# A change to a kernel

A Trainium2 kernel in raw Bass. Each change is traced through the code before it is run; then its result is given, and at the end why.

## The inputs

From the reference program:

~~~python
D_MODEL = 1024
BATCH = 1
SEQ = 256
DEPTH = 2
MEM_LEN = 256
N_BRANCHES = 4
MIX_WIDTH = D_MODEL // N_BRANCHES
HEAD_DIM = 64
MIX_HEADS = MIX_WIDTH // HEAD_DIM
NSA_CMP_LEN = 32
NSA_CMP_STRIDE = 16
NSA_SLC_LEN = 64
NSA_TOP_N = 8
NSA_WINDOW = 512
Q_BLOCK = 128
FORCE_BONUS = 1e4
N_BUCKETS = 32
MAX_DISTANCE = 128
RET_CHUNK = 128
ROPE_BASE = 10000.0
RET_NORM_EPS = 1e-5
RWKV_DECAY_LORA = 32
RWKV_AAA_LORA = 32
RWKV_GATE_LORA = 64
RWKV_GN_EPS = 64e-5
RWKV_SIZES = (MIX_WIDTH, MIX_WIDTH, MIX_WIDTH, RWKV_DECAY_LORA, RWKV_AAA_LORA, RWKV_GATE_LORA)
RWKV_COLS = sum(RWKV_SIZES)
CONV_WIDTH = 3
XA_HEADS = 4
XA_HEAD_DIM = D_MODEL // XA_HEADS
D_FF = 4 * D_MODEL
IN_SIZES = (MIX_WIDTH, 6 * HEAD_DIM, 3 * MIX_HEADS, 4 * MIX_WIDTH, RWKV_COLS, 3 * MIX_WIDTH, N_BRANCHES * D_MODEL)
IN_COLS = sum(IN_SIZES)
RMS_EPS = 1e-6
NEG_INF = -1e30
DEPTH_2 = 1
D_MIX = D_MODEL
SB_HEAD_DIM = 64
D_SB = D_MIX // 2
SB_HEADS = D_SB // SB_HEAD_DIM
BLOCK_Q = 128
LRU_BLOCKS = 4
def setup_inputs(seed=0):
    out = dict(first_inputs(seed))
    for name, value in second_inputs(seed + 1).items():
        if name != "x":
            out[name + "_2"] = value
    return out
def setup_inputs(seed=0):
    import zlib
    import numpy as np
    out = dict(_drawn_inputs(seed))
    spreads = {}
    factors = {'nsa_cmp_pe': 4.692,
     'ret_norm_g': 5.121,
     'rwkv_w2': 3.081,
     'rwkv_a0': 2.768,
     'rwkv_k_k': 5.525,
     'rwkv_k_a': 4.495,
     'rwkv_ln_g': 5.468,
     'rwkv_ln_b': 5.367,
     'ln_xa_pre': 2.763,
     'ln_xa_post': 2.814,
     'ln_mlp_pre': 2.766,
     'ln_mlp_post': 2.922,
     'q_norm_g_2': 8.0,
     'k_norm_g_2': 6.375,
     'lru_conv_b_2': 6.573,
     'lru_wa_2': 2.692,
     'lru_ba_2': 22.869,
     'lru_bx_2': 8.0,
     'conf_dw_b_2': 5.305,
     'conf_ln_g_2': 4.628,
     'conf_ln_b_2': 64.0,
     'conf_pw_b_2': 6.47,
     'norm2_g_2': 4.125}
    for name, (base, spread) in spreads.items():
        noise = np.random.default_rng([zlib.crc32(name.encode()), seed]).standard_normal(out[name].shape)
        drawn = base * np.exp(spread * noise) if base else spread * noise
        out[name] = jnp.asarray(drawn.astype(out[name].dtype))
    for name, factor in factors.items():
        out[name] = (out[name] * factor).astype(out[name].dtype)
    return out
~~~

## The kernel

This version passes the check below. Parts that the changes do not touch are left out, as marked.

~~~python
import collections
import itertools
import math
from contextlib import ExitStack
import numpy as np
import concourse.bass as bass
from concourse import mybir
F32 = mybir.dt.float32
FR = mybir.dt.float32r
ALU = mybir.AluOpType
ACT = mybir.ActivationFunctionType
AX = mybir.AxisListType
MUL, ADD, SUB, MAX = ALU.mult, ALU.add, ALU.subtract, ALU.max
RING = 4
UNIT = 2048
ARENA = 17632
NEG = -1e30
LOOK = 2
MORE = 2
KEYS = 2
CAP = 64
class Cols:
    def __init__(self, items):
        self.at, self.n = {}, 0
# ... lines 25 to 36 left out
PAR2_COLS = Cols([("qg", 1), ("kg", 1), ("cw", 8), ("cb", 2),
                   ("wa", 256), ("wx", 256), ("ba", 2), ("bx", 2), ("lam", 2), ("db", 2),
                   ("lng", 2), ("lnb", 2), ("pw", 512), ("pb", 2), ("og", 8), ("rt", 288)])
# ... lines 40 to 63 left out
    put("iota", np.tile(np.arange(CAP, dtype=np.float32), (128, 1)))
# ... lines 65 to 67 left out
    half = 32
# ... lines 69 to 98 left out
    kc, vc, ks, vs, kw, vw = [list(range(256 + 64 * i, 320 + 64 * i)) for i in range(6)]
# ... lines 100 to 112 left out
    big, wide, half = [(8, 256)] * 2, [(4, 512)] * 2, [(2, 1024)] * 2
    out = []
    for _ in range(2):
# ... lines 116 to 126 left out
        self.sem, self.n = sem, 0
        self.way, self.at = "both", {"both": {}, "few": {}, "many": {}}
    def __call__(self, *name):
        self.n += 1
        self.at[self.way][name] = self.n
        return 1
    def mark(self, *name):
        self.at[self.way][name] = self.n
# ... lines 135 to 138 left out
    def then_inc(self, sem, n):
        return self
# ... lines 141 to 143 left out
    def wait_ge(self, sem, value):
        if value > self.seen.get(sem.name, 0):
            self.seen[sem.name] = value
            if self.e is not None:
                self.e.wait_ge(sem, value)
    def matmul(self, o, a, b, start, stop, skip_group_check=False):
        return Nothing() if self.e is None else self.e.matmul(o, a, b, start=start, stop=stop,
                                                              skip_group_check=skip_group_check)
    def transpose(self, o, a, ident):
        return Nothing() if self.e is None else self.e.transpose(o, a, ident)
    def activation(self, o, a, f, bias=0.0, scale=1.0, accum_out=None):
# ... lines 155 to 158 left out
        return self.e.activation(o, a, f, bias=bias, scale=scale, accum_out=accum_out)
    def tensor_tensor(self, o, a, b, op):
        return Nothing() if self.e is None else self.e.tensor_tensor(o, a, b, op)
# ... lines 162 to 168 left out
        return Nothing() if self.e is None else self.e.scalar_tensor_tensor(out=o, in0=a, scalar=s, in1=b,
                                                                            op0=op0, op1=op1)
# ... lines 171 to 180 left out
    def dma_start(self, o, a):
        return Nothing() if self.e is None else self.e.dma_start(o, a)
class Banks:
    def __init__(self):
        self.now = {"turn": list(range(8)), "had": {}}
# ... lines 186 to 190 left out
    def keep(self, name):
        b, before = self.take(name)
# ... lines 193 to 198 left out
class Layer:
    pass
def build(nc, W, CW, CS, CO, PR, PR2, GB, x_in, mem_in, out, scratch, bias_d, gate_d):
    ctx = ExitStack()
# ... lines 203 to 213 stand in the diff
        gn = sb("gn", 1024)
        with nc.sbuf_tensor("arena", [128, ARENA], F32) as arena:
            pass
        rounded = sb("rounded", ARENA, FR)
        psum = ctx.enter_context(nc.psum_tensor("psum", [128, 8, 512], F32))
        def sem(name):
# ... lines 220 to 226 stand in the diff
        s_gain, s_post, s_mem, s_par2, s_out = (sem(n) for n in ("gain_in", "post_in", "mem_in", "par2_in", "out_done"))
        P, A, V, G = Count(s_pe), Count(s_act), Count(s_dve), Count(s_pool)
        engines = (P, A, V, G)
        banks = collections.defaultdict(int)
        freed = {}
        def C(name):
            o, n = SHAPE_COLS.at[name]
            return cst[:, o:o + n]
# ... lines 235 to 246 left out
        Xv = X[:, :].rearrange("p (t d) -> p t d", t=2)
# ... lines 248 to 251 left out
        def half(b, q=None):
            v = psum[:, b, :].rearrange("p (q n) -> p q n", q=2)
            return v if q is None else v[:, q, :]
        def heads4(b):
            return psum[:, b, :].rearrange("p (h n) -> p h n", h=4)
        def flat(ap):
            return ap.rearrange("p a b -> p (a b)")
        def again(ap, c):
            return flat(ap)[:, 512 * c:512 * c + 512].rearrange("p (h n) -> p h n", h=4)
        ar = {"n": 0, "top": ARENA}
        def al(*dims, of=arena):
            n = int(np.prod(dims))
            o = ar["n"]
            ar["n"] += n
            assert ar["n"] <= ar["top"], (ar["n"], ar["top"])
            v = of[:, o:o + n]
            if len(dims) == 2:
                v = v.rearrange("p (a b) -> p a b", a=dims[0])
            if len(dims) == 3:
                v = v.rearrange("p (a b c) -> p a b c", a=dims[0], b=dims[1])
            return v
# ... lines 273 to 279 left out
        for l in range(2):
# ... lines 281 to 287 left out
            lower = ar["n"]
# ... lines 289 to 314 left out
            beside = ar["n"]
# ... lines 316 to 363 left out
        b2.st = [[al(2, 384) for _ in range(2)] for _ in range(3)]
        b2.rec = [al(2, 256) for _ in range(5)] + [al(2, 8), al(4)]
        b2.cnf = [al(2, 256), al(2, 256), al(1, 256)]
        b2.q = [b2.rec[3], b2.rec[4]]
# ... lines 368 to 394 stand in the diff
        n_units = len(units)
        u_moe = n_units - 192
        u_taps = u_moe - 8
        n_ring = u_moe + LOOK
        def slot_of(u):
            if u < n_ring + RING:
                return u % RING, u - RING
            if u < n_ring + RING + MORE:
                return RING + u - n_ring - RING, None
# ... lines 404 to 437 stand in the diff
                    of, n = freed[before]
                    pe.wait_ge(of.sem, n)
                banks[name] = b
                return b
            def mm(o, pairs, start=True, stop=True, skip=False):
                n = len(pairs)
                for i, (a, b) in enumerate(pairs):
                    ins = pe.matmul(o, a, b, start and i == 0, stop and i == n - 1, skip)
                return ins
# ... lines 447 to 453 left out
            def unit():
# ... lines 455 to 461 stand in the diff
                n = wh.shape[2] // 128
# ... lines 463 to 468 left out
            def proj_rows(rhs, *name):
                u, wh, wl = unit()
# ... lines 471 to 478 left out
            def norm(xn, *name):
                for t in range(2):
                    for j in range(2):
                        b = bank(*name, t, j)
                        pe.wait_ge(s_dve, V[(*name, "xn", t)])
# ... lines 484 to 487 left out
            def tok_out(lhs, *name, between=None):
# ... lines 489 to 491 left out
                for q in range(4):
                    u, wh, wl = unit()
# ... lines 494 to 502 left out
            def stats(src, *name):
                b = bank(*name)
                mm(psum[:, b, :], [(C("bones"), flat(src))]).then_inc(s_pe, P(*name))
# ... lines 506 to 521 left out
            for l in range(2):
# ... lines 523 to 792 left out
                acc = {(t, j): bank("mlpout", l, t, j, keep=True) for t in range(2) for j in range(2)}
# ... lines 794 to 796 left out
                def down(g):
                    for j in range(2):
                        u, wh, wl = unit()
                        pe.wait_ge(s_dve, V["hh", g, 2, l])
                        for t in range(2):
                            ts = slice(128 * t, 128 * t + 128)
                            ins = mm3(psum[:, acc[t, j], :], [((hh[g % 2][0][:, k, ts], hh[g % 2][1][:, k, ts]),
                                                              (wh[:, k, :], wl[:, k, :])) for k in range(4)],
                                      start=g == 0, stop=g == 7)
                            ins.then_inc(s_pe, P("mlpout", l, t, j))
                        P.mark("unit", u)
                    P.mark("down", g, l)
# ... lines 809 to 854 left out
            def group_norm(i, n, sqa):
                b = bank("gn", i)
                pe.wait_ge(s_dve, V["gnsq", i])
                mm(psum[:, b, 0:256], [(C("ones"), sqa[:, j, :]) for j in range(n)]).then_inc(s_pe, P("gn", i))
# ... lines 859 to 869 stand in the diff
                        ins = mm(half(banks["cu",], j), [(w[:, i, :], b2.zu[:, j, k:k + 256])], start=k == 0, stop=k == 30)
                ins.then_inc(s_pe, P("cu"))
                P.mark("unit", u)
            cu, ct1, _ = b2.cnf
# ... lines 874 to 933 left out
            pe.wait_ge(s_dve, V["n2"])
# ... lines 935 to 938 left out
            pe.wait_ge(s_dve, V["gw"])
            mm(psum[:, b, 0:32], [(C("s_lt_t"), mo.mk[:, 0, :])])
# ... lines 941 to 1024 stand in the diff
                def expert_in(e):
                    for nm in ("dg", "du"):
                        two = [unit() for _ in range(2)]
# ... lines 1028 to 1037 left out
                def expert_out(e):
                    for j in range(2):
                        u, wh, wl = unit()
# ... lines 1041 to 1050 left out
                for e in range(32):
                    if e < 31:
                        expert_in(e + 1)
# ... lines 1054 to 1062 stand in the diff
            def gone(*name):
                freed[name] = (A, A.n)
# ... lines 1065 to 1081 stand in the diff
                    act(n.rs[:, 2 + t:3 + t], n.rs[:, t:t + 1], ACT.Sqrt, *name, "rt", t, bias=C("eps6"), scale=1.0 / 1024)
            def norm_cut(dst, *name):
# ... lines 1084 to 1088 left out
            def post_add(name, l, rs, tmp):
                for j in range(2):
                    for t in range(2):
                        ac.wait_ge(s_pe, P[name, l, t, j])
                        act(tmp[:, 0:512], psum[:, banks[name, l, t, j], :], ACT.Square, name, "sq", t, j, l,
                            acc=rs[:, 2 * t + j:2 * t + j + 1])
# ... lines 1095 to 1101 left out
            ac.dma_start(par[:, :], PR).then_inc(s_par, 16)
            ac.dma_start(Xv, x_in.rearrange("b (t p) d -> p (b t) d", t=2)).then_inc(s_x, 16)
# ... lines 1104 to 1497 left out
            ac.wait_ge(s_dve, V["n2", "xn", 1])
# ... lines 1499 to 1506 left out
            def store(*name):
                ac.wait_ge(s_dve, V[name])
# ... lines 1509 to 1575 stand in the diff
                    for i in (0, 2):
# ... lines 1577 to 1592 left out
                    unit()
# ... lines 1594 to 1608 stand in the diff
                ve.tensor_copy(o, a).then_inc(s_dve, V(*name))
# ... lines 1610 to 1621 left out
            def gone(*name):
                freed[name] = (V, V.n)
            def lower(dst, src, *name):
                tt(dst[1], src, dst[0].bitcast(F32), SUB, *name)
# ... lines 1626 to 1640 stand in the diff
                    rec(n.rs[:, 2 + t:3 + t], n.rs[:, 2 + t:3 + t])
                    ve.wait_ge(s_gain, 16 * (gain_of["".join(map(str, name))] + 1))
                    stt(n.xn[:, t, :], src[:, t, :], n.rs[:, 2 + t:3 + t], gn[:, :], MUL, MUL, *name, "xn", t)
            def norm_cut(dst, *name, full=None):
                for t in range(2):
                    for j in range(2):
                        sl = (slice(None), slice(4 * j, 4 * j + 4), slice(128 * t, 128 * t + 128))
                        pv = heads4(banks[(*name, t, j)])
                        ve.wait_ge(s_act, A[(*name, "hi", t, j)])
# ... lines 1650 to 1653 left out
            def post_add(name, l, gb, n, rs, tmp):
# ... lines 1655 to 1659 left out
                for t in range(2):
                    for j in range(2):
                        js = slice(512 * j, 512 * j + 512)
# ... lines 1663 to 1665 left out
            def wide(ap, n):
# ... lines 1667 to 1671 left out
            for l in range(2):
# ... lines 1673 to 1675 left out
                if l == 0:
                    for h in range(4):
                        ve.wait_ge(s_pe, P["bias", h])
# ... lines 1679 to 2148 left out
            for t in range(2):
                for j in range(2):
                    js = slice(512 * j, 512 * j + 512)
# ... lines 2152 to 2160 left out
            lg, oh, l3, gw, oh1, mk_, posm = mo.lg, mo.oh, mo.l3, mo.gw, mo.oh1, mo.mk, mo.posm
# ... lines 2162 to 2192 left out
            ts(mo.flag, mo.flg[:, 0:1], CAP + 0.5, None, ALU.is_gt, None, "flag")
            tt(posm, psum[:, b, 0:64].rearrange("p (t n) -> p t n", t=2), mk_, MUL)
            tt(posm, posm, mk_, ADD)
# ... lines 2196 to 2252 stand in the diff
                    for i in (0, 2):
                        unit()
                        ve.wait_ge(s_act, A["dg", e, i])
                        stt(sg[:, i:i + 2, :], sg[:, i:i + 2, :], 1.0, half(banks["dg", e, i]), ADD, MUL)
# ... lines 2257 to 2264 left out
                def expert_out(e):
                    for j in range(2):
                        unit()
                        for t in range(2):
                            xs = Xv[:, t, 512 * j:512 * j + 512]
# ... lines 2270 to 2278 left out
        def pool(gp, branch):
            def gain(name):
                i = gain_of[name]
                gp.dma_start(gn[:, 0:1024], GB[rows[i]:rows[i] + 1, :].broadcast_to([128, 1024])).then_inc(s_gain, 16)
            def post(dst, i):
                gp.dma_start(dst[:, 0:1024], GB[i:i + 1, :].broadcast_to([128, 1024])).then_inc(s_post, 16)
            def gates(l):
                for n in range(16):
# ... lines 2287 to 2291 left out
                    gp.dma_start(gate_d[:, 512 * g:512 * g + 512], flat(layers[l].stg[n % 2])).then_inc(s_gate[n % 2], 16)
# ... lines 2293 to 2301 left out
            for l in range(2):
# ... lines 2303 to 2312 left out
                gp.dma_start(flat(L.cw), CW[l]).then_inc(s_cmp, 16)
# ... lines 2314 to 2320 left out
                gp.memset(flat(L.aPz), 0.0).then_inc(s_pool, G("aPz"))
                gp.memset(flat(L.rPz), 0.0).then_inc(s_pool, G("aPz0", l))
# ... lines 2323 to 2328 left out
                for m in range(4):
                    gp.dma_start(flat(L.Gt[:, 8 * m:8 * m + 8, :]), gate_d[:, 2048 * m:2048 * m + 2048]).then_inc(s_gin[m], 16)
                gp.dma_start(L.mem, mem_in.rearrange("b (t p) d -> p (b t) d", t=2)).then_inc(s_mem, 16)
                for m in BRANCHES[1:3]:
                    for jj in range(4):
                        js = slice(2 * jj, 2 * jj + 2)
                        gp.wait_ge(s_dve, V["merge", m, jj, l])
                        gp.wait_ge(s_pool, G.n)
                        gp.tensor_tensor(L.mg[:, js, :], L.mg[:, js, :], L.mt[:, js, :], ADD).then_inc(s_pool, G("sum", m, jj, l))
                gp.wait_ge(s_dve, V["mem", l, "xn", 1])
                gain(f"xa{l}")
                post(L.gb, 7 * l)
                gp.wait_ge(s_dve, V["xa", l, "xn", 1])
# ... lines 2342 to 2344 left out
                gp.wait_ge(s_dve, V["mlp", l, "xn", 1])
                gain("mix1" if l == 0 else "n1")
                gp.wait_ge(s_pe, P["mlp start", l])
                gp.wait_ge(s_act, A["mlp", l, "hi", 1, 1])
                gp.wait_ge(s_dve, V["mlp", l])
                if l:
                    gp.dma_start(par2, PR2).then_inc(s_par2, 16)
                post(L.gb2, 7 * l + 2)
# ... lines 2353 to 2370 stand in the diff
            branch(gp, (G,), few, many, ())
# ... lines 2372 to 2385 stand in the diff
            for u in range(1, n_ring + RING + MORE):
                if u == n_ring + RING:
                    sp.wait_ge(s_pe, P["b2 end"])
                    sp.wait_ge(s_act, A["ynorm", 0])
                    sp.wait_ge(s_dve, V["b2 end"])
# ... lines 2391 to 2423 left out
        for _ in range(2):
# ... lines 2425 to 2430 left out
        def _(eng):
            sync(Seq(eng), fork)
        @block.gpsimd
        def _(eng):
            pool(Seq(eng), fork)
        @block.scalar
        def _(eng):
            scalar(Seq(eng), fork)
        @block.tensor
        def _(eng):
            tensor(Seq(eng), fork)
        @block.vector
        def _(eng):
# ... lines 2444 to 2482 left out
    put("og", tiles(i["out_norm_g_2"][0], 8))
# ... lines 2484 to 2487 left out
    plan, parts = pieces(), []
# ... lines 2489 to 2560 left out
~~~

## The check

Each version is built for the chip and then run in the instruction-level simulator with its race detector on. The run must end, and the outputs must be finite and agree with the reference within bounds. A version can fail by a data race, a semaphore race, a deadlock, NaN or inf, wrong values, a read of memory that it has not written, or a refusal by the build. The simulator fills memory that was never written with NaN and refuses most reads of bytes that still belong to an earlier tile.

## Change 1, to the kernel above

~~~diff
--- before.py
+++ after.py
@@ -203,11 +203,15 @@
     with ctx:
         def sb(name, n, dt=F32):
             return ctx.enter_context(nc.sbuf_tensor(name, [128, n], dt))
-        ring = sb("ring", RING * UNIT)
+        with nc.sbuf_tensor("ring", [128, RING * UNIT], F32) as ring:
+            pass
+        ring_low = sb("ring_low", RING * UNIT, FR)
         cst = sb("cst", SHAPE_COLS.n)
         par = sb("par", PAR_COLS.n)
         X = sb("resid", 2048)
         hl = sb("hl", 3 * 4096, FR)
+        with nc.sbuf_tensor("ht_raw", [128, 4096], F32) as ht_raw:
+            pass
         ht = sb("ht", 4096, FR)
         ax = sb("ax", 4096, FR)
         hx = sb("hx", 1024, FR)
@@ -220,7 +224,7 @@
             return ctx.enter_context(nc.semaphore(name))
         s_pe, s_act, s_dve, s_pool = sem("tensor_done"), sem("scalar_done"), sem("vector_done"), sem("pool_done")
         s_const, s_par, s_x, s_once = sem("const_in"), sem("par_in"), sem("x_in"), sem("once_in")
-        s_w = [sem(f"weights_in{n}") for n in range(RING + MORE)]
+        s_w = [sem(f"weights_in{n}") for n in range(RING + 2 * MORE)]
         s_hank, s_bias, s_cmp, s_rope, s_decay = (sem(n) for n in ("hankel", "bias_in", "cmp_in", "rope_in", "decay_in"))
         s_gate = [sem(f"gate_out{n}") for n in range(2)]
         s_gin = [sem(f"gate_in{n}") for n in range(4)]
@@ -368,27 +372,35 @@
         b2.sq, b2.rb = b2.rec[1], b2.rec[2]
         ar["n"] = 0
         mo = Place()
-        slots = [ring[:, UNIT * n:UNIT * n + UNIT] for n in range(RING)] + [al(UNIT) for _ in range(MORE)]
+        slots = [ring[:, UNIT * n:UNIT * n + UNIT] for n in range(RING)]
+        lows = [ring_low[:, UNIT * n:UNIT * n + UNIT] for n in range(RING)]
+        for _ in range(MORE):
+            lows.append(rounded[:, ar["n"]:ar["n"] + UNIT])
+            slots.append(al(UNIT))
+        for n in range(MORE):
+            lows.append(ht[:, UNIT * n:UNIT * n + UNIT])
+            slots.append(ht_raw[:, UNIT * n:UNIT * n + UNIT])
         mo.dsg = arena[:, ar["n"]:ar["n"] + 1024].rearrange("p (k n) -> p k n", k=4)
         mo.XS = [al(2, 1024, of=rounded) for _ in range(2)]
-        third = rounded[:, ar["n"]:ar["n"] + 2048]
+        odd = [rounded[:, ar["n"]:ar["n"] + 2048]]
         mo.hf = al(8, 256)
-        out_of = rounded[:, ar["n"]:ar["n"] + 3072]
         mo.n2 = Place()
-        ye = al(3072)
-        mo.n2.xn, mo.n2.junk, mo.n2.rs = ye[:, 0:2048].rearrange("p (t d) -> p t d", t=2), ye[:, 2048:3072], al(8)
-        mo.YE = [tuple(out_of[:, 1024 * n + 512 * i:1024 * n + 512 * i + 512] for i in range(2)) for n in range(3)]
+        mo.YE = [rounded[:, ar["n"] + 1024 * i:ar["n"] + 1024 * i + 1024] for i in range(2)]
+        mo.n2.xn = al(2, 1024)
+        odd.append(rounded[:, ar["n"]:ar["n"] + 2048])
+        mo.n2.junk = al(2048)[:, 0:1024]
+        mo.n2.rs = al(8)
         mo.lg, mo.oh, mo.l3, mo.s4, mo.gw = al(2, 36), al(2, 4), al(2, 32), al(2, 16), al(2, 32)
         mo.oh1, mo.mk, mo.posm, mo.flg = al(2, 32), al(2, 32), al(2, 32), al(4)
         mo.flag = mo.flg[:, 1:2].bitcast(mybir.dt.int32)
-        mo.gs = al(4)
-        mo.gu, mo.sg = [al(512) for _ in range(3)], al(256)
+        mo.gs = al(32)
+        assert ar["n"] <= ARENA - PAR2_COLS.n
+        mo.gu, mo.sg, mo.hid = gn[:, 0:1024], par[:, 0:256], par[:, 256:512]
         ar["top"] = ARENA
-        mo.OH = [al(2, 256, of=rounded) for _ in range(2)]
-        mo.OG = [gn[:, 512 * g:512 * g + 512].rearrange("p (t n) -> p t n", t=2) for g in range(2)]
+        mo.OH = [al(2, 512, of=rounded) for _ in range(2)]
         mo.SE = [al(2, 128, of=rounded) for _ in range(3)]
-        pairs = [ax[:, 0:2048], ax[:, 2048:4096], third]
-        mo.XE = [x.rearrange("p (k e s t) -> p k e s t", k=8, e=2, s=2) for x in pairs]
+        mo.XE = [[ax[:, 0:2048], ax[:, 2048:4096]], odd]
+        mo.XE = [[x.rearrange("p (k n) -> p k n", k=4) for x in xs] for xs in mo.XE]
         mo.aT = [hx[:, 512 * g:512 * g + 512].rearrange("p (k s t) -> p k s t", k=4, s=2) for g in range(2)]
         units = [u for us in pieces() for u in us]
         at_w = list(itertools.accumulate([0] + [128 * k * w for k, w in units]))
@@ -404,34 +416,47 @@
             n, _ = slot_of(u - RING - MORE)
             return n, u - RING - MORE
         slot_at, slot_had, landed = {}, {}, {}
-        times = [0] * (RING + MORE)
-        for u in range(n_units):
-            slot_at[u], had = slot_of(u)
-            slot_had[u] = had if had is not None and had >= 0 else None
-            times[slot_at[u]] += 16
-            landed[u] = times[slot_at[u]]
+        for way in ("few", "many"):
+            times = [0] * len(slots)
+            for u in range(n_units):
+                n, had = slot_of(u)
+                m = u - n_ring - RING
+                if way == "few" and m >= MORE:
+                    n = (m + RING) % len(slots)
+                    n = n if n >= RING else (n_ring + n) % RING
+                    had = u - len(slots) if m >= 2 * MORE else None
+                times[n] += 16
+                slot_at[way, u], landed[way, u] = n, times[n]
+                slot_had[way, u] = had if had is not None and had >= 0 else None
+        def way():
+            return "few" if P.way == "few" else "many"
         hls = [hl[:, 4096 * i:4096 * i + 4096] for i in range(3)]
+        uppers = [hls[(u_moe + 2 + i) % 3][:, 2048 * j:2048 * j + 2048] for i in range(3) for j in range(2)]
         def whole(u):
             return u_taps <= u < u_taps + 4
-        def halves_of(u, wide):
-            if not wide or u < u_moe + LOOK:
-                before = u - 3
-                while whole(before):
-                    before -= 3
-                return hls[u % 3], before
-            turn = [hls[(u_moe + i) % 3] for i in range(3)] + [ht[:, :]]
-            at = u - u_moe
-            return turn[at % 4], (u - 3 if at == 2 else u - 4) if at != 3 else None
-        def parts(u, wide):
+        def before(u):
+            m = u - n_ring
+            if P.way == "few" and m >= 0:
+                return u_moe - 1 if m < 2 else u_moe if m < 4 else u_moe + 1 if m < 6 else u - 6
+            u -= 3
+            while whole(u):
+                u -= 3
+            return u
+        def parts(u):
             k, w = units[u]
-            s, _ = halves_of(u, wide)
-            n = k * w
-            return (s[:, 0:n].rearrange("p (k n) -> p k n", k=k), s[:, 2048:2048 + n].rearrange("p (k n) -> p k n", k=k))
+            if P.way == "few" and u >= n_ring:
+                hi, lo = uppers[(u - n_ring) % 6], lows[slot_at["few", u]]
+            else:
+                hi, lo = hls[u % 3][:, 0:2048], hls[u % 3][:, 2048:4096]
+            return tuple(x[:, 0:k * w].rearrange("p (k n) -> p k n", k=k) for x in (hi, lo))
+        def raw(u):
+            k, w = units[u]
+            return slots[slot_at[way(), u]][:, 0:k * w].rearrange("p (k n) -> p k n", k=k)
         rows = [GAINS.index(n) + 7 * l for l in range(2) for n in GAINS[3:]] + [14, 15]
         gain_of = {name: i for i, name in enumerate(["mix0", "mem0", "xa0", "mlp0", "mix1", "mem1", "xa1", "mlp1", "n1", "n2"])}
         def tensor(pe, branch):
             turn = Banks()
-            now = {"unit": 0, "wide": False}
+            now = {"unit": 0}
             def bank(*name, keep=False):
                 b, before = turn.keep(name) if keep else turn.take(name)
                 if before in freed:
@@ -455,7 +480,7 @@
                 u = now["unit"]
                 now["unit"] = u + 1
                 pe.wait_ge(s_dve, V["lo", u])
-                return u, *parts(u, now["wide"])
+                return u, *parts(u)
             def proj(rhs, *name):
                 u, wh, wl = unit()
                 b = bank(*name)
@@ -859,11 +884,11 @@
             def taps(n):
                 u = now["unit"]
                 now["unit"] = u + 1
-                pe.wait_ge(s_w[slot_at[u]], landed[u])
+                pe.wait_ge(s_w[slot_at["many", u]], landed["many", u])
                 if n == 0:
                     bank("cu", keep=True)
                     pe.wait_ge(s_dve, V["zu"])
-                w = slots[slot_at[u]].rearrange("p (k n) -> p k n", k=16)
+                w = raw(u)
                 for i in range(16):
                     j, k = divmod(16 * n + i, 31)
                     if j < 2:
@@ -941,84 +966,102 @@
             mm(psum[:, b, 32:64], [(C("ones"), mo.mk[:, 0, :]), (C("s_lt_t"), mo.mk[:, 1, :])])
             mm(psum[:, b, 64:96], [(C("ones"), mo.mk[:, 0, :]), (C("ones"), mo.mk[:, 1, :])]).then_inc(s_pe, P("counts"))
             def few():
-                now["wide"] = True
-                acc = {(t, j): bank("moe", t, j, keep=True) for t in range(2) for j in range(2)}
-                def gather(g, *ks):
-                    for k in ks:
-                        b = bank("gather", g, k)
-                        pe.wait_ge(s_dve, V["oh", g])
-                        pe.wait_ge(s_dve, V["xl"])
+                for n in range(8):
+                    bank("few", n, keep=True)
+                into, beside = 4, 6
+                acc = {(t, j): 2 * t + j for t in range(2) for j in range(2)}
+                def gather(g, i, b):
+                    pe.wait_ge(s_dve, V["oh", g])
+                    pe.wait_ge(s_dve, V["xl"])
+                    for k in (2 * i, 2 * i + 1):
                         for s in range(2):
-                            ins = mm(psum[:, b, 256 * s:256 * s + 256],
-                                     [(mo.XS[s][:, t, 128 * k:128 * k + 128], mo.OH[g % 2][:, t, :]) for t in range(2)])
-                        ins.then_inc(s_pe, P("gather", g, k))
+                            o = psum[:, b + k % 2, :].rearrange("p (e s n) -> p e s n", e=4, s=2)[:, :, s, :]
+                            for t in range(2):
+                                oh = mo.OH[g % 2][:, t, :].rearrange("p (e s n) -> p e s n", e=4, s=2)[:, :, 0, :]
+                                ins = pe.matmul(o, mo.XS[s][:, t, 128 * k:128 * k + 128], oh, t == 0, t == 1)
+                    ins.then_inc(s_pe, P("gather", g, i))
                 def place(e):
-                    b = bank("place", e)
-                    i = 128 * (e % 2)
-                    pe.wait_ge(s_pool, G["og", e // 2])
+                    g, i = divmod(e, 4)
+                    b = beside + 1
+                    pe.wait_ge(s_dve, V["oh", g])
                     for t in range(2):
-                        ins = pe.transpose(psum[:, b, 128 * t:128 * t + 128], mo.OG[e // 2 % 2][:, t, i:i + 128], C("ident"))
+                        ins = pe.transpose(psum[:, b, 128 * t:128 * t + 128],
+                                           mo.OH[g % 2][:, t, 128 * i:128 * i + 128].bitcast(F32), C("ident"))
+                    if i == 0:
+                        for n in range(4):
+                            ins = mm(psum[:, b, 256 + n:257 + n],
+                                     [(mo.OH[g % 2][:, t, 128 * n:128 * n + 128].bitcast(F32), mo.gw[:, t, e + n:e + n + 1])
+                                      for t in range(2)])
                     ins.then_inc(s_pe, P("place", e))
                 def gate_up(e, q):
-                    p, i = e // 2, e % 2
-                    b = bank("gu", e, q)
+                    g, i = divmod(e, 4)
                     for c in range(2):
                         u, wh, wl = unit()
-                        pe.wait_ge(s_act, A["x", p, 4 * c + 3])
+                        pe.wait_ge(s_act, A["x", g, 2 * c + 1])
                         for k in range(4):
-                            x = mo.XE[p % 3][:, 4 * c + k, i, :, :].rearrange("p s t -> p (s t)")
-                            pe.matmul(psum[:, b, :], x, wh[:, k, :], c == 0 and k == 0, False)
-                            ins = pe.matmul(psum[:, b, :], x, wl[:, k, :], False, c == 1 and k == 3)
+                            x = mo.XE[g % 2][c][:, k, 128 * i:128 * i + 128]
+                            pe.matmul(psum[:, into + q, :], x, wh[:, k, :], c == 0 and k == 0, False)
+                            ins = pe.matmul(psum[:, into + q, :], x, wl[:, k, :], False, c == 1 and k == 3)
                         ins.then_inc(s_pe, P("gu", e, q))
                         P.mark("unit", u)
                 def turn_(e):
-                    b = bank("turn", e)
-                    pe.wait_ge(s_act, A["gu", e, 1])
+                    pe.wait_ge(s_act, A["gu", e])
                     for q in range(2):
                         for k in range(4):
-                            ins = mm(half(b, q)[:, CAP * k:CAP * k + CAP],
-                                     [(mo.gu[(2 * e + q) % 3][:, 128 * k:128 * k + 128], C("fold"))])
+                            ins = mm(half(beside, q)[:, CAP * k:CAP * k + CAP],
+                                     [(mo.gu[:, 512 * q + 128 * k:512 * q + 128 * k + 128], C("fold"))])
                     ins.then_inc(s_pe, P("turn", e))
                 def down(e):
                     for j in range(2):
                         u, wh, wl = unit()
-                        b = bank("ye", e, j)
                         pe.wait_ge(s_dve, V["aT", e])
                         for k in range(4):
                             a = mo.aT[e % 2][:, k, :, :].rearrange("p s t -> p (s t)")
-                            pe.matmul(psum[:, b, :], a, wh[:, k, :], k == 0, False)
-                            ins = pe.matmul(psum[:, b, :], a, wl[:, k, :], False, k == 3)
-                        ins.then_inc(s_pe, P("ye", e, j))
+                            pe.matmul(psum[:, beside + j, :], a, wh[:, k, :], k == 0, False)
+                            ins = pe.matmul(psum[:, beside + j, :], a, wl[:, k, :], False, k == 3)
+                        ins.then_inc(s_pe, P("ye", e))
                         P.mark("unit", u)
                 def scatter(e):
-                    pe.wait_ge(s_dve, V["SE", e])
-                    for j in range(2):
-                        pe.wait_ge(s_dve, V["YE", e, j])
-                        for t in range(2):
+                    pe.wait_ge(s_act, A["SE", e])
+                    pe.wait_ge(s_dve, V["YE", e])
+                    for t in range(2):
+                        for j in range(2):
                             for s in range(2):
-                                ins = pe.matmul(psum[:, acc[t, j], :], mo.SE[e % 3][:, t, :], mo.YE[(2 * e + j) % 3][s],
+                                ins = pe.matmul(psum[:, acc[t, j], :], mo.SE[e % 3][:, t, :], mo.YE[s][:, 512 * j:512 * j + 512],
                                                 e == 0 and s == 0, e == 31 and s == 1)
-                            ins.then_inc(s_pe, P("moe", t, j))
-                        P.mark("scatter", e, j)
-                gather(0, *range(8))
+                        ins.then_inc(s_pe, P("moe", t))
+                    P.mark("scatter", e)
+                for i in range(4):
+                    if i >= 2:
+                        pe.wait_ge(s_act, A["x", 0, i - 2])
+                    gather(0, i, beside if i % 2 else into)
+                pe.wait_ge(s_act, A["x", 0, 3])
                 place(0)
+                pe.wait_ge(s_act, A["SE", 0])
+                gather(1, 0, beside)
                 gate_up(0, 0)
                 gate_up(0, 1)
                 for e in range(32):
-                    g = e // 4 + 1
+                    g, i = divmod(e + 5, 4)
                     if e < 31:
+                        pe.wait_ge(s_act, A["gu", e])
                         gate_up(e + 1, 0)
+                    if e:
+                        pe.wait_ge(s_dve, V["YE", e - 1])
+                    else:
+                        pe.wait_ge(s_act, A["x", 1, 0])
                     turn_(e)
                     if e < 31:
                         place(e + 1)
-                    if g < 8 and e % 4 in (1, 2):
-                        gather(g, *((0, 1) if e % 4 == 1 else (4, 5)))
-                    if e < 31:
                         gate_up(e + 1, 1)
-                    if g < 8 and e % 4 in (1, 2):
-                        gather(g, *((2, 3) if e % 4 == 1 else (6, 7)))
+                        pe.wait_ge(s_act, A["SE", e + 1])
+                        pe.wait_ge(s_dve, V["hid", e])
+                    if g < 8:
+                        gather(g, i, beside)
                     if e:
                         scatter(e - 1)
+                    if g < 8:
+                        pe.wait_ge(s_act, A["x", g, i])
                     down(e)
                 scatter(31)
             def many():
@@ -1054,9 +1097,10 @@
                     expert_out(e)
             branch(pe, (P,), few, many, (now, turn.now))
         def scalar(ac, branch):
-            now = {"unit": 0, "split": 0, "look": LOOK, "wide": False}
-            def act(o, a, f, *name, bias=0.0, scale=1.0, acc=None):
-                ac.wait_ge(s_act, A.n)
+            now = {"unit": 0, "split": 0}
+            def act(o, a, f, *name, bias=0.0, scale=1.0, acc=None, after=True):
+                if after:
+                    ac.wait_ge(s_act, A.n)
                 ac.activation(o, a, f, bias, scale, acc).then_inc(s_act, A(*name))
             def copy(o, a, *name):
                 act(o, a, ACT.Copy, *name)
@@ -1065,17 +1109,17 @@
             def unit():
                 u = now["unit"]
                 now["unit"] = u + 1
-                while now["split"] <= min(u + now["look"], n_units - 1):
-                    v = now["split"]
-                    now["split"] = v + 1
-                    if whole(v):
-                        continue
-                    s, before = halves_of(v, now["wide"])
-                    n = units[v][0] * units[v][1]
-                    ac.wait_ge(s_w[slot_at[v]], landed[v])
-                    if before is not None and before >= 0:
-                        ac.wait_ge(s_pe, P["unit", before])
-                    copy(s[:, 0:n], slots[slot_at[v]][:, 0:n], "hi", v)
+                while now["split"] <= min(u + LOOK, n_units - 1):
+                    upper()
+            def upper():
+                v = now["split"]
+                now["split"] = v + 1
+                if whole(v):
+                    return
+                ac.wait_ge(s_w[slot_at[way(), v]], landed[way(), v])
+                if before(v) >= 0:
+                    ac.wait_ge(s_pe, P["unit", before(v)])
+                act(parts(v)[0], raw(v), ACT.Copy, "hi", v, after=False)
             def norm(src, n, *name):
                 for t in range(2):
                     act(n.junk, src[:, t, :], ACT.Square, *name, "sq", t, acc=n.rs[:, t:t + 1])
@@ -1509,67 +1553,62 @@
                 ac.dma_start(out.rearrange("b (t p) d -> p (b t) d", t=2), Xv).then_inc(s_out, 16)
                 ac.wait_ge(s_out, 16)
             def few():
-                now["wide"], now["look"] = True, LOOK + 1
-                def gather(g, *ks):
-                    for k in ks:
-                        ac.wait_ge(s_pe, P["gather", g, k])
-                        for i in range(2):
-                            p = 2 * g + i
-                            if p >= 3:
-                                ac.wait_ge(s_pe, P["gu", 2 * p - 5, 1])
-                            copy(mo.XE[p % 3][:, k, :, :, :], psum[:, banks["gather", g, k], :].rearrange(
-                                "p (s e t) -> p e s t", s=2, e=4)[:, 2 * i:2 * i + 2, :, :], "x", p, k)
-                        gone("gather", g, k)
+                into, beside = 4, 6
+                def cut(n):
+                    for _ in range(n):
+                        if now["split"] < n_units:
+                            upper()
+                def pair(b):
+                    return flat(psum[:, b:b + 2, :])
+                def gather(g, i, b):
+                    ac.wait_ge(s_pe, P["gather", g, i])
+                    act(flat(mo.XE[g % 2][i // 2][:, 2 * (i % 2):2 * (i % 2) + 2, :]), pair(b), ACT.Copy, "x", g, i, after=False)
                 def place(e):
                     ac.wait_ge(s_pe, P["place", e])
-                    if e:
-                        ac.wait_ge(s_dve, V["aT", e - 1])
-                    act(mo.sg, psum[:, banks["place", e], 0:256], ACT.Copy, "gs", e, scale=2.0,
-                        acc=mo.gs[:, e % 4:e % 4 + 1])
-                def gate_up(e, q):
-                    n = 2 * e + q
-                    unit()
-                    unit()
-                    ac.wait_ge(s_pe, P["gu", e, q])
-                    if n >= 3:
-                        ac.wait_ge(s_pe, P["turn", (n - 3) // 2])
-                    act(mo.gu[n % 3], psum[:, banks["gu", e, q], :], ACT.Copy, "gu", e, q,
-                        scale=mo.gs[:, e % 4:e % 4 + 1] if q else 1.0)
-                    gone("gu", e, q)
+                    if e % 4 == 0:
+                        act(mo.gs[:, e:e + 4], psum[:, beside + 1, 256:260], ACT.Copy, "gs", e // 4, scale=2.0, after=False)
+                    act(flat(mo.SE[e % 3]), psum[:, beside + 1, 0:256], ACT.Copy, "SE", e, after=False)
+                def gate_up(e):
+                    ac.wait_ge(s_pe, P["gu", e, 1])
+                    act(mo.gu, pair(into), ACT.Copy, "gu", e, after=False)
                 def turn_(e):
                     ac.wait_ge(s_pe, P["turn", e])
-                    act(mo.sg, half(banks["turn", e], 0), ACT.Silu, "sg", e)
-                    ac.wait_ge(s_dve, V["sgu", e])
-                    if e >= 2:
-                        ac.wait_ge(s_pe, P["ye", e - 2, 1])
-                    copy(mo.aT[e % 2][:, :, 0, :], mo.sg.rearrange("p (k n) -> p k n", k=4), "aT", e)
+                    if e:
+                        ac.wait_ge(s_dve, V["hid", e - 1])
+                    act(mo.sg, half(beside, 0), ACT.Silu, "sg", e, after=False)
                 def down(e):
-                    for j in range(2):
-                        n = 2 * e + j
-                        unit()
-                        ac.wait_ge(s_pe, P["ye", e, j])
-                        if n >= 3:
-                            ac.wait_ge(s_pe, P["scatter", (n - 3) // 2, (n - 3) % 2])
-                        copy(mo.YE[n % 3][0], psum[:, banks["ye", e, j], :], "YE", e, j)
-                gather(0, *range(8))
+                    ac.wait_ge(s_pe, P["ye", e])
+                    if e:
+                        ac.wait_ge(s_pe, P["scatter", e - 1])
+                    ac.wait_ge(s_act, A["gs", e // 4])
+                    act(mo.YE[0], pair(beside), ACT.Copy, "YE", e, scale=mo.gs[:, e:e + 1], after=False)
+                for i in range(4):
+                    gather(0, i, beside if i % 2 else into)
+                cut(2)
                 place(0)
-                gate_up(0, 0)
-                gate_up(0, 1)
+                gather(1, 0, beside)
+                cut(2)
+                gate_up(0)
+                cut(2)
                 for e in range(32):
-                    g = e // 4 + 1
-                    if e < 31:
-                        gate_up(e + 1, 0)
+                    g, i = divmod(e + 5, 4)
+                    if e:
+                        down(e - 1)
+                    cut(2)
                     turn_(e)
                     if e < 31:
                         place(e + 1)
-                    if g < 8 and e % 4 in (1, 2):
-                        gather(g, *((0, 1) if e % 4 == 1 else (4, 5)))
+                    cut(2)
                     if e < 31:
-                        gate_up(e + 1, 1)
-                    if g < 8 and e % 4 in (1, 2):
-                        gather(g, *((2, 3) if e % 4 == 1 else (6, 7)))
-                    down(e)
-                store("few")
+                        gate_up(e + 1)
+                    if g < 8:
+                        gather(g, i, beside)
+                    cut(2)
+                down(31)
+                for t in range(2):
+                    ac.wait_ge(s_dve, V["few", t])
+                    ac.dma_start(out[0, 128 * t:128 * t + 128, :], Xv[:, t, :]).then_inc(s_out, 16)
+                ac.wait_ge(s_out, 32)
             def many():
                 sg = mo.dsg
                 def expert_in(e):
@@ -1594,15 +1633,17 @@
                 store("many")
             branch(ac, (A,), few, many, (now,))
         def vector(ve, branch):
-            now = {"unit": 0, "split": 0, "look": LOOK, "wide": False}
-            def tt(o, a, b, op, *name):
-                ve.wait_ge(s_dve, V.n)
+            now = {"unit": 0, "split": 0}
+            def tt(o, a, b, op, *name, after=True):
+                if after:
+                    ve.wait_ge(s_dve, V.n)
                 ve.tensor_tensor(o, a, b, op).then_inc(s_dve, V(*name))
             def ts(o, a, s1, s2, op0, op1, *name):
                 ve.wait_ge(s_dve, V.n)
                 ve.tensor_scalar(o, a, s1, s2, op0, op1).then_inc(s_dve, V(*name))
-            def stt(o, a, s, b, op0, op1, *name):
-                ve.wait_ge(s_dve, V.n)
+            def stt(o, a, s, b, op0, op1, *name, after=True):
+                if after:
+                    ve.wait_ge(s_dve, V.n)
                 ve.scalar_tensor_tensor(o, a, s, b, op0, op1).then_inc(s_dve, V(*name))
             def copy(o, a, *name):
                 ve.wait_ge(s_dve, V.n)
@@ -1626,15 +1667,16 @@
             def unit():
                 u = now["unit"]
                 now["unit"] = u + 1
-                while now["split"] <= min(u + now["look"], n_units - 1):
-                    v = now["split"]
-                    now["split"] = v + 1
-                    if whole(v):
-                        continue
-                    s, _ = halves_of(v, now["wide"])
-                    n = units[v][0] * units[v][1]
-                    ve.wait_ge(s_act, A["hi", v])
-                    tt(s[:, 2048:2048 + n], slots[slot_at[v]][:, 0:n], s[:, 0:n].bitcast(F32), SUB, "lo", v)
+                while now["split"] <= min(u + LOOK, n_units - 1):
+                    lower_part()
+            def lower_part():
+                v = now["split"]
+                now["split"] = v + 1
+                if whole(v):
+                    return
+                hi, lo = parts(v)
+                ve.wait_ge(s_act, A["hi", v])
+                tt(lo, raw(v), hi.bitcast(F32), SUB, "lo", v, after=False)
             def norm(src, n, *name):
                 for t in range(2):
                     ve.wait_ge(s_act, A[(*name, "rt", t)])
@@ -2196,57 +2238,51 @@
             gone("counts")
             ts(posm, posm, -1.0, None, ADD, None, "posm")
             def few():
-                now["wide"], now["look"] = True, LOOK + 1
+                into, beside = 4, 6
+                def cut(n):
+                    for _ in range(n):
+                        if now["split"] < n_units:
+                            lower_part()
                 def prep(g):
+                    if g >= 2:
+                        ve.wait_ge(s_pe, P["place", 4 * g - 5])
                     for t in range(2):
-                        if g >= 2:
-                            ve.wait_ge(s_pe, P["gather", g - 2, 7])
-                            ve.wait_ge(s_pool, G["og", 2 * g - 3])
-                        tt(mo.OH[g % 2][:, t, :].rearrange("p (e n) -> p e n", e=4),
-                           posm[:, t, 4 * g:4 * g + 4].unsqueeze(2).broadcast_to([128, 4, 64]),
-                           C("iota").unsqueeze(1).broadcast_to([128, 4, 64]), ALU.is_equal, "oh", g)
-                def place(e):
-                    b = banks["place", e]
-                    ve.wait_ge(s_act, A["gs", e])
-                    if e >= 3:
-                        ve.wait_ge(s_pe, P["scatter", e - 3, 1])
-                    ts(mo.SE[e % 3], psum[:, b, 0:256].rearrange("p (t n) -> p t n", t=2), 0.0, None, ALU.is_gt, None, "SE", e)
-                    gone("place", e)
+                        for s in range(2):
+                            tt(mo.OH[g % 2][:, t, :].rearrange("p (e s n) -> p e s n", e=4, s=2)[:, :, s, :],
+                               posm[:, t, 4 * g:4 * g + 4].unsqueeze(2).broadcast_to([128, 4, 64]),
+                               C("iota").unsqueeze(1).broadcast_to([128, 4, 64]), ALU.is_equal, "oh", g, after=False)
                 def turn_(e):
-                    b = banks["turn", e]
                     ve.wait_ge(s_act, A["sg", e])
-                    tt(mo.sg, mo.sg, half(b, 1), MUL, "sgu", e)
-                    gone("turn", e)
-                    ve.wait_ge(s_act, A["aT", e])
-                    lower((mo.aT[e % 2][:, :, 0, :], mo.aT[e % 2][:, :, 1, :]), mo.sg.rearrange("p (k n) -> p k n", k=4),
-                          "aT", e)
+                    tt(mo.hid, mo.sg, half(beside, 1), MUL, "hid", e)
+                    if e >= 2:
+                        ve.wait_ge(s_pe, P["ye", e - 2])
+                    hi, lo = (mo.aT[e % 2][:, :, s, :] for s in range(2))
+                    hid = mo.hid.rearrange("p (k n) -> p k n", k=4)
+                    copy(hi, hid)
+                    tt(lo, hid, hi.bitcast(F32), SUB, "aT", e)
                 def down(e):
-                    for j in range(2):
-                        unit()
-                        ve.wait_ge(s_act, A["YE", e, j])
-                        lower(mo.YE[(2 * e + j) % 3], psum[:, banks["ye", e, j], :], "YE", e, j)
-                        gone("ye", e, j)
+                    ve.wait_ge(s_act, A["YE", e])
+                    stt(mo.YE[1], flat(psum[:, beside:beside + 2, :]), mo.gs[:, e:e + 1], mo.YE[0].bitcast(F32), MUL, SUB,
+                        "YE", e, after=False)
+                ve.wait_ge(s_dve, V["posm"])
                 prep(0)
-                place(0)
-                for _ in range(4):
-                    unit()
+                prep(1)
+                cut(6)
                 for e in range(32):
-                    if e < 31:
-                        unit()
-                        unit()
+                    cut(1)
+                    if e:
+                        down(e - 1)
+                    cut(1)
+                    if e % 4 == 3 and e < 27:
+                        prep((e + 5) // 4)
                     turn_(e)
-                    if e % 4 == 0 and e < 28:
-                        prep(e // 4 + 1)
-                    if e < 31:
-                        place(e + 1)
-                        unit()
-                        unit()
-                    down(e)
+                    cut(4)
+                down(31)
                 for t in range(2):
+                    ve.wait_ge(s_pe, P["moe", t])
                     for j in range(2):
                         js = slice(512 * j, 512 * j + 512)
-                        ve.wait_ge(s_pe, P["moe", t, j])
-                        tt(Xv[:, t, js], Xv[:, t, js], psum[:, banks["moe", t, j], :], ADD, "few")
+                        tt(Xv[:, t, js], Xv[:, t, js], psum[:, 2 * t + j, :], ADD, "few", t, after=False)
             def many():
                 sg = mo.dsg
                 def expert_in(e):
@@ -2353,18 +2389,6 @@
             gp.wait_ge(s_dve, V["n1", "xn", 1])
             gain("n2")
             def few():
-                for p in range(16):
-                    g, i = divmod(2 * p, 4)
-                    gp.wait_ge(s_dve, V["oh", g])
-                    if p >= 2:
-                        gp.wait_ge(s_pe, P["place", 2 * p - 3])
-                    for t in range(2):
-                        o = mo.OH[g % 2][:, t, 64 * i:64 * i + 128].rearrange("p (e n) -> p e n", e=2).bitcast(F32)
-                        og = mo.OG[p % 2][:, t, :].rearrange("p (e s n) -> p e s n", e=2, s=2)
-                        for s in range(2):
-                            gp.wait_ge(s_pool, G.n)
-                            gp.tensor_tensor(og[:, :, s, :], o, mo.gw[:, t, 2 * p:2 * p + 2].unsqueeze(2).broadcast_to([128, 2, 64]),
-                                             MUL).then_inc(s_pool, G("og", p))
                 gp.wait_ge(s_gain, 16 * len(rows))
             def many():
                 gp.wait_ge(s_gain, 16 * len(rows))
@@ -2372,14 +2396,13 @@
         def sync(sp, branch):
             def load(u):
                 k, w = units[u]
-                had = slot_had[u]
-                if had is not None and whole(had):
+                n, had = slot_at[way(), u], slot_had[way(), u]
+                if had is not None and (whole(had) or P.way == "few" and had >= n_ring):
                     sp.wait_ge(s_pe, P["unit", had])
                 elif had is not None:
                     sp.wait_ge(s_dve, V["lo", had])
-                sp.dma_start(slots[slot_at[u]][:, 0:k * w],
-                             bass.AP(tensor=W.tensor, offset=at_w[u], ap=[[k * w, 128], [1, k * w]])
-                             ).then_inc(s_w[slot_at[u]], 16)
+                sp.dma_start(slots[n][:, 0:k * w], bass.AP(tensor=W.tensor, offset=at_w[u], ap=[[k * w, 128], [1, k * w]])
+                             ).then_inc(s_w[n], 16)
             load(0)
             sp.wait_ge(s_x, 16)
             sp.wait_ge(s_const, 16)
~~~

### Trace

1. Inventory, in diff order.
- `ring`, `ht_raw`: F32 views under FR `ring_low`, `ht`. `s_w` grows from 6 to 8.
- `mo` places: 8 `slots`/`lows`, `odd`, `YE`, `n2.*`, `gs`, `gu` on `gn`, `sg`/`hid` on `par`, wider `OH`, `XE`.
- Unit tables keyed by way; `before`, `parts`, `raw`, `uppers`.
- `taps` uses `raw(u)`.
- PE `few`: fixed banks, 0-3 accumulators, 4-5 `into`, 6-7 `beside`.
- ACT: `after=False`, `upper`, new `few`, two output DMAs.
- DVE: `after=False`, `lower_part`, new `few`.
- Pool `few`: OG products removed.
- SP `load`: slot and wait by way.

2. Arena, in words: slots 4096; XS 4096 → 8192; hf 2048 → 10240; xn 2048 → 12288; junk 2048 → 14336; rs 8; lg..gw 240; oh1..flg 196; gs 32 → 14812. `PAR2_COLS.n` = 12+512+8+4+512+2+8+288 = 1346, so the assert is 14812 <= 16286. OH adds 2048 → 16860, SE 768 → 17628, against 17632. It fits by 16 bytes per partition.

3. Does `YE` collide with `XE`'s odd half? `mo.YE` takes 10240..12288, the bytes of xn. `odd[0]` is hf; `odd.append` comes after xn's `al`, so `odd[1]` is 12288..14336, junk. They are disjoint. xn's last purpose is XS; gather waits `V["xl"]`, and YE comes far later.

4. Few slot map. With m = u - n_ring - 4: m=0,1 → slots 4,5; m=2,3 → 6,7, had None; m=4 → n=0 → `n_ring % 4`, had u-8 = n_ring, which sits there. m=8 → slot 4, had m=0. The pre-branch loads stop at m=1, where both ways agree, so `way()` returning "many" is harmless there. Each reload waits `P["unit", had]`, so one `s_w` never counts two DMAs in flight.

5. Is `lo` overwriting its raw slot safe? `tt(lo, raw(v), hi.bitcast(F32), SUB, ...)` is elementwise over identical addresses. ACT's read of raw precedes through `A["hi", v]`; the reload waits for the matmul. Separate FR names keep the DMA writes on F32 tensors.

6. `uppers`: units n_ring+0,1 take `hls[(u_moe+2)%3]`, last held by u_moe-1; +2,+3 take u_moe's; +4,+5 take u_moe+1's; then u-6. `before` returns exactly those. `split` enters at u_moe+2 = n_ring.

7. Slots 6,7 are `ht_raw` and load with had None. Who last touches ht? PE, ACT and DVE work ahead of the flag. SP enters `few` through `branch`, whose flag wait is left out; the flag follows DVE's posting of n2 and PE's of counts. The printed lines do not contradict this. The setting of `P.way` inside `branch` is also left out; ACT already looks up `P["place", e]` under it.

8. Could the cuts deadlock? Number expert units idx; m' = idx-2. Before the loop, PE uses idx 0,1 (already split), then 2,3 (m' 0,1, first ACT cut). ACT's m' 2,3 need unit u_moe, then gu, then 4,5, then 6,7 needing m' 0,1. PE gate_up(1,0) uses m' 2,3; gate_up(1,1) 4,5; down(0) 6,7. DVE has cut 6, then 1+1, before `turn_(0)`. Trip e: ACT's first cut is m' 6e+6, before = 6e, unit idx 6e+2, which is down(e-1), already awaited by `P["ye", e-1]`. The second needs gate_up(e+1,0), issued before turn; the third needs gate_up(e+1,1), awaited by gu. DMA reuse at distance 8 asks for older units. At the end, `now["split"] < n_units` stops both engines. No cycle.

9. Banks 6,7. Start: gather(0,1) and (0,3) alternate on `A["x",0,1]`; place(0) follows x(0,3); gather(1,0) follows `A["SE",0]`; turn_(0) follows x(1,0). Trip e: turn_ waits `V["YE", e-1]`, which itself follows ACT's YE read. place writes bank 7 while ACT/DVE read bank 6. gather waits SE(e+1) for 7 and hid(e) for 6. down waits x(g,i). At e=27..30, g is 8 but SE and hid are still awaited. At e=31, place is absent and down waits aT(31), after hid. Banks 4,5: gate_up waits `A["gu", e]`. All orders close.

10. All eight banks are taken by `keep`. Whether "cu" and earlier keeps have been returned lies in omitted lines. Each taken bank waits for its freed record.

11. SBUF reuse. XE: gather(2,0) runs at e=3 after gate_up(4,·), so group 0's reads are over; matmuls complete in order. OH: prep(g) waits place(4g-5), last of g-2, and gather(g-2) is older. SE[e%3]: place(e) on PE follows scatter(e-3), so ACT's wait covers it. YE: ACT waits scatter(e-1), DVE waits ACT. gu: gu(e+1,1) follows turn(e). aT waits ye(e-2). sg waits hid(e-1). The new hi copy and lo subtraction keep their `V.n` waits.

12. `after=False` on one engine: does one consume a fresh result? YE reads `gs`, guarded by `ac.wait_ge(s_act, A["gs", e // 4])`. DVE's YE gets gs through `A["YE", e]`. prep reads posm after `V["posm"]`. Hi/lo cross engines by semaphore. The final X additions touch disjoint columns.

13. Arithmetic. Gather lays columns (e s t), hi then lo, matching `128 * i`. OH repeats each one-hot for both s, so its transpose is SE directly, and OH.T @ gw gives the gate on both row halves; scale 2.0 matches the old accumulated sum. Moving the factor after down is linear. Gather's second start clears bits only; s=0 is finished and its data stay. The gs columns 256..259 likewise start after the transposes completed. Accumulators start at e=0, s=0 per bank.

14. Legality: DVE's `stt` takes one PSUM input plus SBUF; ACT reads two adjacent banks; no Pool operand is in PSUM. `taps` now takes its shape from `units[u]`; that those entries are 16×128 is in omitted lines. `par` holding 512 dead columns is likewise unseen. Removing Pool's OG leaves no reader of `G["og"]` in the shown few.

15. Output: each half waits `V["few", t]`, whose additions wait `P["moe", t]`, posted after both j banks of t. `s_out` reaches 32.

16. No fault follows from the printed lines. The riskiest access is the DMA into `ht_raw` without a reuse wait, resting on the branch's flag; next is `lo` written in the raw slot, closed by `P["unit", had]`. Residual risk sits in the omitted bank keeping, tap shapes and `par` width. The forecast is a pass.

Verdict before the run: it passes the check (chance of passing: 77 in 100).

### Result

The version passed the check.

## Why change 1 passed

A near version failed with a data race:

~~~text
PsumBankConflict: PSUM bank conflict (core 0): PE WRITE(psum) and the earlier Activation READ(psum) both use PSUM bank 7, partitions 0-31, and nothing orders them: the earlier instruction is Activation instruction #769 and engine PE is only synchronized with Activation instructions through #768.
Prior Instruction I-3523 : ACT Activation out=[dt.float32@arena_set+14784:[[17632, 128], [1, 4]]] in=[dt.float32@psum_set+3840:[[4096, 128], [1, 4]], 0, 2, 0] func=ActivationFunctionType.Copy  update:S[scalar_done]++1
[cut]
~~~

From that version to this one:

~~~diff
--- before.py
+++ after.py
@@ -1038,5 +1038,5 @@
                 pe.wait_ge(s_act, A["x", 0, 3])
                 place(0)
-                pe.wait_ge(s_act, A["gs", 0])
+                pe.wait_ge(s_act, A["SE", 0])
                 gather(1, 0, beside)
                 gate_up(0, 0)
@@ -1566,7 +1566,7 @@
                 def place(e):
                     ac.wait_ge(s_pe, P["place", e])
-                    act(flat(mo.SE[e % 3]), psum[:, beside + 1, 0:256], ACT.Copy, "SE", e, after=False)
                     if e % 4 == 0:
                         act(mo.gs[:, e:e + 4], psum[:, beside + 1, 256:260], ACT.Copy, "gs", e // 4, scale=2.0, after=False)
+                    act(flat(mo.SE[e % 3]), psum[:, beside + 1, 0:256], ACT.Copy, "SE", e, after=False)
                 def gate_up(e):
                     ac.wait_ge(s_pe, P["gu", e, 1])
~~~

PSUM bank 7 is where this most easily breaks. `place(e)` leaves the transposes in columns 0 to 255 and, when `e % 4 == 0`, the gates in 256 to 259. ScalarE then reads the bank twice, but inside the loop PE's latest wait on ScalarE before `gather(g, i, beside)` writes banks 6 and 7 is the one for `A["SE", e + 1]`; the wait for `V["hid", e]` beside it is on VectorE and does not cover the gs read.

Here the `"gs"` activation is issued before the `"SE"` one. ScalarE's queue is strict FIFO, as the Trainium skill's TensorE page states, and both bump `scalar_done`, so the SE count covers both reads.

The near version issued SE first. Its message names an Activation read at `psum_set+3840`, which is 7 × 512 + 256, with output at `arena_set+14784`. `mo.gs` begins at 14780, so this is `gs[:, 4:8]`, expert 4. PE was synchronized through #768, likely the SE copy; the gs read is #769. The PE write is likely `gather(2, 0)` in trip 3.

At the start, the near version's `pe.wait_ge(s_act, A["gs", 0])` covered both reads, gs then being last; the new order needs `A["SE", 0]`. The rule, from the message and the skill's PSUM page, is that two engines on one bank and quadrant must be ordered, even at different columns.

The trace in hindsight. The forecast was right. Step 9 decided it, but only partly: it ordered bank 7 by "gather waits SE(e+1) for 7" and never named the second ScalarE read there, the gs copy, or the issue order that lets the SE count cover it. Step 13 mentions "gs columns 256..259" only for the PE start flags. The space total recounts to 17628 of 17632. Steps 7, 10 and 14 rested on left-out lines (the branch flag, earlier kept banks, tap shapes and `par` width); the pass settles these for the checked run only. Chip behaviour: not run.

To carry over. When one semaphore count is to release a PSUM bank that an engine reads several times, including reads made only on some trips, check that the awaited instruction is the last of those reads, a later compute instruction or drain of the same engine, or an instruction issued behind a wait that covers that last read, on every trip.
